# A change to a kernel

A Trainium2 kernel in raw Bass. Each change is traced through the code before it is run; then its result is given, and at the end why.

## The inputs

From the reference program:

~~~python
D_MODEL = 1024
BATCH = 1
SEQ = 256
DEPTH = 1
GRID_W = 64
N_MEM = 256
EPS = 1e-6
ATT_HEADS = 8
ATT_KV_HEADS = 2
ATT_HEAD_DIM = 64
ATT_WIDTH = ATT_HEADS * ATT_HEAD_DIM
KV_WIDTH = ATT_KV_HEADS * ATT_HEAD_DIM
ROPE_THETA = 10000.0
Q_BLOCK = 128
SGU_GROUPS = 4
SGU_WIDTH = 512
SGU_GROUP_CH = SGU_WIDTH // SGU_GROUPS
SGU_CHUNK = 128
IN_COLS = ATT_WIDTH + 2 * KV_WIDTH + 2 * SGU_WIDTH + 2 * D_MODEL
X_HEADS = 4
X_HEAD_DIM = 128
X_WIDTH = X_HEADS * X_HEAD_DIM
N_GROUPS = 4
EXPERTS_PER_GROUP = 4
N_EXPERTS = N_GROUPS * EXPERTS_PER_GROUP
TOP_K = 2
D_EXPERT = 512
DEPTH_2 = 2
N_MIXERS = 4
HEADS_PER_GROUP = 4
GROUP_WIDTH = D_MODEL // N_MIXERS
HD = GROUP_WIDTH // HEADS_PER_GROUP
MIX_WIDTH = N_MIXERS * GROUP_WIDTH
NSA_HEADS = HEADS_PER_GROUP
NSA_CMP_LEN = 32
NSA_CMP_STRIDE = 16
NSA_CMP_HIDDEN = 4 * HD
NSA_SEL_LEN = 64
NSA_TOPK = 16
NSA_WINDOW = 512
DIFF_HEADS = HEADS_PER_GROUP
DIFF_QK_DIM = HD // 2
DIFF_V_DIM = HD
GLA_HEADS = HEADS_PER_GROUP
HG_DK = HD
def setup_inputs(seed=0):
    out = dict(first_inputs(seed))
    for name, value in second_inputs(seed + 1).items():
        if name != "x":
            out[name + "_2"] = value
    return out
def setup_inputs(seed=0):
    import zlib
    import numpy as np
    out = dict(_drawn_inputs(seed))
    spreads = {}
    factors = {'nsa_qk_gain_2': 3.591,
     'diff_qk_gain_2': 3.562,
     'gla_norm_2': 2.947,
     'hgrn_norm_2': 3.634,
     'ple_norm_2': 19.249,
     'diff_lambda_2': 2.776,
     'diff_norm_2': 4.055}
    for name, (base, spread) in spreads.items():
        noise = np.random.default_rng([zlib.crc32(name.encode()), seed]).standard_normal(out[name].shape)
        drawn = base * np.exp(spread * noise) if base else spread * noise
        out[name] = __import__('jax').numpy.asarray(drawn.astype(out[name].dtype))
    for name, factor in factors.items():
        out[name] = (out[name] * factor).astype(out[name].dtype)
    return out
~~~

## The kernel

This version passes the check below. Parts that the changes do not touch are left out, as marked.

~~~python
from contextlib import ExitStack, contextmanager
import math
import numpy as np
import concourse.bass as bass
from concourse import mybir
F32 = mybir.dt.float32
F32R = mybir.dt.float32r
ALU = mybir.AluOpType
ACT = mybir.ActivationFunctionType
AXX = mybir.AxisListType.X
P = 128
SEQ = 256
# ... lines 13 to 27 left out
MH = 4
# ... lines 29 to 83 left out
class Signal:
    def __init__(self, sem):
        self.sem, self.total, self.base = sem, 0, 0
    def inc(self, ins, by=1):
        ins.then_inc(self.sem, by)
        self.total += by
        return ins
    def at(self, k):
        return self.base + k
# ... lines 93 to 107 left out
def build(nc, ctx, A, consts_dram, const_cols, out):
# ... lines 109 to 122 left out
    def stage():
        for s in signals.values():
            s.base = s.total
# ... lines 126 to 140 left out
    psum = ctx.enter_context(nc.psum_tensor("psum", [P, 8 * BANK], F32))
    def bank(b, n=1):
# ... lines 143 to 183 left out
    class Experts:
        def __init__(self, gate, up, down, n_experts, n_chunks):
            self.gate, self.up, self.down, self.E, self.C = gate, up, down, n_experts, n_chunks
            self.steps = n_experts * n_chunks
            self.n0 = ws.count
# ... lines 189 to 191 left out
            ws.count = self.n0 - 4 + 12 * self.steps
# ... lines 193 to 199 left out
        def number(self, k, i, cur=True):
            if not cur:
                k -= 8
            return (self.n0 + k, 0) if isinstance(i, int) and i == 0 else (self.n0 - 4 + k, i)
# ... lines 204 to 247 left out
                    N_EXP2, FF_STEPS)
        stream_matrix(A["ple_w_proj_2"][i])
        stream_matrix(A["ple_w_gate_2"][i])
    RAW, FINE = ws.RAW, ws.FINE
    params_loaded = S("params_loaded")
    arrived = [ctx.enter_context(nc.semaphore(f"piece_in_raw_slot{s}")) for s in range(RAW)]
    hi_ready, lo_ready, used = (ctx.enter_context(nc.semaphore(n)) for n in
                                ("piece_hi_ready", "piece_lo_ready", "pieces_used"))
    def count_after(num, off=1):
        return num[1] * 12 + (num[0] + off)
    def raw_view(buf, slots, num, a, width):
        w = buf[:, num[0] % slots, :].rearrange("p (a n) -> p a n", a=a)
        return w if width * a == 1024 else w[:, :, 0:width]
    def then_registers(e):
        e.sem_inc(passed_waits, 1)
    def load_piece(sp, num, src, a, width):
        if not (isinstance(num[1], int) and num[0] + 12 * num[1] < RAW):
            sp.wait_ge(lo_ready, count_after(num, 1 - RAW))
            if not isinstance(num[1], int):
                then_registers(sp)
        sp.dma_start(raw_view(ring, RAW, num, a, width), src).then_inc(arrived[num[0] % RAW], 16)
    def make_hi(e, num, a=2, width=FF):
        e.wait_ge(arrived[num[0] % RAW], num[1] * 16 + 16 * (num[0] // RAW + 1))
        if not (isinstance(num[1], int) and num[0] + 12 * num[1] < FINE):
            e.wait_ge(used, count_after(num, 1 - FINE))
        sc.activation(raw_view(ring_hi, FINE, num, a, width), raw_view(ring, RAW, num, a, width), ACT.Copy) \
            .then_inc(hi_ready, 1)
    def make_lo(e, num, a=2, width=FF):
        e.wait_ge(hi_ready, count_after(num))
        v.tensor_tensor(raw_view(ring_lo, FINE, num, a, width), raw_view(ring, RAW, num, a, width),
                        raw_view(ring_hi, FINE, num, a, width).bitcast(F32), ALU.subtract).then_inc(lo_ready, 1)
    def make_his(e, pcs):
        for p in pcs:
            make_hi(e, (p.n, 0), p.a, p.width)
    def make_los(e, pcs):
        for p in pcs:
            make_lo(e, (p.n, 0), p.a, p.width)
    def not_early(pcs):
        return [p for p in pcs if not p.early]
    def three_passes(out_, lhsT, rhs, start, stop):
        pe.matmul(out_, lhsT[0], rhs[0], start=start, stop=False)
        pe.matmul(out_, lhsT[0], rhs[1], start=False, stop=False)
        return pe.matmul(out_, lhsT[1], rhs[0], start=False, stop=stop)
    passed_waits = ctx.enter_context(nc.semaphore("passed_waits"))
    to_load, to_take = list(ws.items), list(ws.items)
    taken = [0]
    def take(n):
        got = [to_take.pop(0) for _ in range(n)]
        taken[0] = got[-1].n + 1
        return got
    def take_early():
        got = [p for p in to_take[:ws.AHEAD] if isinstance(p, Piece)]
        for p in got:
            p.early = True
            taken[0] = p.n + 1
        return got
    def issue_loads(sp):
        while to_load and isinstance(to_load[0], Piece) and to_load[0].n + 1 - RAW <= taken[0]:
            p = to_load.pop(0)
            load_piece(sp, (p.n, 0), p.src, p.a, p.width)
    def sync_stage(block):
        @block.sync
        def _(sp):
            issue_loads(sp)
    def transposes(jobs, width, dst, scale=None):
        done, free_v, free_s = S("transposed"), S("bank_copied_dve"), S("bank_copied_act")
        split = isinstance(dst, tuple)
        groups = [list(range(i, min(i + 4, len(jobs)))) for i in range(0, len(jobs), 4)]
        assert len(groups) <= 8
        with stage() as block:
            sync_stage(block)
            @block.tensor
            def _(e):
                for g, group in enumerate(groups):
                    for m, n in enumerate(group):
                        last = pe.transpose(psum[0:width, g * BANK + m * P:g * BANK + (m + 1) * P], jobs[n], ident)
                    done.inc(last)
            def source(g, n0, a, b):
                return psum[0:width, g * BANK + a - n0:g * BANK + b - n0]
            def parts(group):
# ... lines 328 to 339 stand in the diff
                                last = v.tensor_tensor(dst[1][:, a:b], source(g, n0, a, b), hi, ALU.subtract)
                            else:
                                last = v.scalar_tensor_tensor(out=dst[1][:, a:b], in0=source(g, n0, a, b), scalar=k,
                                                              in1=hi, op0=ALU.mult, op1=ALU.subtract)
                        free_v.inc(last)
                    elif g % 2 == 0:
                        e.wait_ge(done.sem, done.at(g + 1))
                        free_v.inc(v.tensor_copy(dst[:, n0:todo[-1][1]], source(g, n0, n0, todo[-1][1])))
# ... lines 348 to 354 stand in the diff
                    for a, b, k in todo:
                        to = dst[0] if split else dst
                        last = sc.activation(to[:, a:b], source(g, n0, a, b), ACT.Copy, scale=1.0 if k is None else k)
                    free_s.inc(last)
    def row_rms(block, src, rinv, junk, ss, rms):
        sq, rms_done = S("squares_summed"), S("rms_done")
        @block.scalar
        def _(e):
            for h in range(HALVES):
                sq.inc(sc.activation(junk[:, h, :], src[:, h, :], ACT.Square, accum_out=ss[:, h:h + 1]))
            e.wait_ge(sq.sem, sq.at(HALVES))
            rms_done.inc(sc.activation(rms, ss, ACT.Sqrt, scale=1.0 / D, bias=eps))
    def flat(pair):
        return tuple(t[:].rearrange("p k n -> p (k n)") for t in pair)
    def normed_T(src, gain, dst, xn=None):
        with ExitStack() as st:
            if xn is None:
                xn = tmp(st, "xn", [P, HALVES, D])
            ss, rms, rinv = (tmp(st, n, [P, HALVES]) for n in ("ss", "rms", "rinv"))
            dve = S("dve_chain")
            with stage() as block:
                sync_stage(block)
                row_rms(block, src, rinv, xn, ss[:], rms[:])
                rms_done = S("rms_done")
                @block.vector
                def _(e):
                    e.wait_ge(rms_done.sem, rms_done.at(1))
                    dve.inc(v.reciprocal(rinv[:], rms[:]))
                    e.wait_ge(dve.sem, dve.total)
                    for h in range(HALVES):
                        dve.inc(v.tensor_scalar(xn[:, h, :], src[:, h, :], rinv[:, h:h + 1], None, ALU.mult))
            transposes([xn[:, h, k * P:(k + 1) * P] for k in range(KT) for h in range(HALVES)], P,
                       flat(dst), scale=gain[:])
    def product(lhsT, kt, cols, copy_to=None, add_to=None):
        chunks = [(c, min(FF, cols - c)) for c in range(0, cols, FF)]
        per = kt // 2
        got = take(per * len(chunks))
        of_chunk = [got[n * per:(n + 1) * per] for n in range(len(chunks))]
        to_split = [not_early(c) for c in of_chunk] + [take_early()]
        free_v, free_s = S("bank_copied_dve"), S("bank_copied_act")
        with stage() as block:
            sync_stage(block)
            @block.tensor
            def _(e):
                for n, (c, width) in enumerate(chunks):
                    if n >= 4:
                        e.wait_ge(free_v.sem, free_v.at(n - 3))
                        if add_to is None:
                            e.wait_ge(free_s.sem, free_s.at(n - 3))
                    for q, p in enumerate(of_chunk[n]):
                        e.wait_ge(lo_ready, p.n + 1)
                        w = [raw_view(r, FINE, (p.n, 0), 2, width) for r in (ring_hi, ring_lo)]
                        for a in range(2):
                            k = 2 * q + a
                            for h in range(HALVES):
                                last = three_passes(bank((2 * n + h) % 8)[:, 0:width],
                                                    [x_[:, k, h * P:(h + 1) * P] for x_ in lhsT], [w_[:, a, :] for w_ in w],
                                                    k == 0, k == kt - 1)
                        last.then_inc(used, 1)
            @block.vector
            def _(e):
                make_los(e, to_split[0])
                for n, (c, width) in enumerate(chunks):
                    make_los(e, to_split[n + 1])
                    e.wait_ge(used, of_chunk[n][-1].n + 1)
                    if add_to is None:
                        free_v.inc(v.tensor_copy(copy_to[:, 0, c:c + width], bank(2 * n % 8)[:, 0:width]))
                    else:
                        for h in range(HALVES):
                            to = add_to[:, h, c:c + width]
                            last = v.tensor_tensor(to, to, bank((2 * n + h) % 8)[:, 0:width], ALU.add)
                        free_v.inc(last)
            @block.scalar
            def _(e):
                make_his(e, to_split[0])
                for n, (c, width) in enumerate(chunks):
                    make_his(e, to_split[n + 1])
                    if add_to is None:
                        e.wait_ge(used, of_chunk[n][-1].n + 1)
                        free_s.inc(sc.activation(copy_to[:, 1, c:c + width], bank((2 * n + 1) % 8)[:, 0:width], ACT.Copy))
    def product_T(rhsT, dst):
        got = take(KT // 2)
        to_split = not_early(got) + take_early()
        copied = S("bank_copied_dve")
        with stage() as block:
            sync_stage(block)
            @block.tensor
            def _(e):
                for q, p in enumerate(got):
# ... lines 444 to 455 left out
            def _(e):
                make_los(e, to_split)
                e.wait_ge(used, got[-1].n + 1)
                copied.inc(v.tensor_copy(dst[:], psum[:, 0:4 * BANK].rearrange("p (j n) -> p j n", j=4)[:, :, 0:SEQ]))
    def last_bc(ap, n):
        return ap.unsqueeze(len(ap.shape)).to_broadcast([*ap.shape, n])
    def row_bc(ap, groups):
        for _ in groups:
            ap = ap.unsqueeze(1)
        return ap.to_broadcast([P, *groups, ap.shape[-1]])
    def group_norms(items):
        dve, act, sums, roots = S("dve_chain"), S("act_chain"), S("group_sums"), S("group_roots")
        with ExitStack() as st:
# ... lines 469 to 472 left out
            with stage() as block:
                sync_stage(block)
                @block.vector
                def _(e):
                    for (src, _, _, _), q in zip(items, sq):
                        dve.inc(v.tensor_tensor(q[:], src, src, ALU.mult))
                    e.wait_ge(dve.sem, dve.total)
                    for q, s_ in zip(sq, ss):
                        sums.inc(v.tensor_reduce(s_[:], q[:], AXX, ALU.add))
                    for i, (src, dst, gain, d) in enumerate(items):
                        e.wait_ge(roots.sem, roots.at(i + 1))
                        dve.inc(v.reciprocal(ss[i][:], rt[i][:]))
                        e.wait_ge(dve.sem, dve.total)
                        dve.inc(v.tensor_tensor(dst, src, last_bc(ss[i][:], d), ALU.mult))
                        e.wait_ge(dve.sem, dve.total)
                        dve.inc(v.tensor_tensor(dst, dst, row_bc(gain, [HALVES, n[i]]), ALU.mult))
                @block.scalar
                def _(e):
                    for i, (_, _, _, d) in enumerate(items):
                        e.wait_ge(sums.sem, sums.at(i + 1))
                        roots.inc(sc.activation(rt[i][:], ss[i][:], ACT.Sqrt, scale=1.0 / d, bias=eps))
    def attend(jobs, scale):
# ... lines 495 to 499 left out
        for j in jobs:
            j["nh"], j["tiles"], j["rows"] = len(j["heads"]), (j["keys"] + P - 1) // P, min(P, j["keys"])
            total = j["nh"] * j["tiles"]
            j["groups"] = [(a, min(a + 4, total)) for a in range(0, total, 4)]
            n_kept += "keep" in j
            j["kept"], j["pT0"] = n_kept, n_pT
            n_pT += len(j["groups"])
            n_pT_s += len(j["groups"]) == 2
            j["pT_s"] = n_pT_s
        with ExitStack() as st:
# ... lines 510 to 523 left out
            with stage() as block:
                sync_stage(block)
                @block.tensor
                def _(e):
                    def score(m):
# ... lines 529 to 533 left out
                        for h, (qT, kT, _) in enumerate(j["heads"]):
# ... lines 535 to 538 left out
                    for m in range(len(jobs)):
# ... lines 540 to 544 left out
                        for a, b in j["groups"]:
# ... lines 546 to 551 left out
                        if len(j["groups"]) == 2:
                            e.wait_ge(pT_s.sem, pT_s.at(j["pT_s"]))
                        for h, (_, _, vals) in enumerate(j["heads"]):
# ... lines 555 to 559 left out
                def _(e):
                    step = make_step(e)
                    def shift(m):
# ... lines 563 to 567 left out
                        if "mask" in j:
                            step(v.scalar_tensor_tensor(out=E, in0=s_, scalar=scale, in1=row_bc(j["mask"], [j["nh"]]),
                                                        op0=ALU.mult, op1=ALU.add))
                        else:
                            step(v.tensor_scalar(E, s_, scale, None, ALU.mult))
# ... lines 573 to 576 left out
                    for m in range(len(jobs)):
# ... lines 578 to 582 left out
                        a, b = j["groups"][0]
# ... lines 584 to 588 left out
                        if len(j["groups"]) == 2:
# ... lines 590 to 592 left out
                        if j.get("accumulate"):
                            O = O_[m % 2][:, 0:j["nh"] * j["dv"]].rearrange("p (h k) -> p h k", h=j["nh"])
                            step(v.tensor_tensor(O, o_, last_bc(ri, j["dv"]), ALU.mult))
                            step(v.tensor_tensor(j["dst"], j["dst"], O, ALU.add))
                        else:
                            step(v.tensor_tensor(j["dst"], o_, last_bc(ri, j["dv"]), ALU.mult))
                @block.scalar
                def _(e):
# ... lines 601 to 612 left out
                    for m in range(len(jobs)):
                        j, E, s_, PT, t_, o_ = views(m)
                        if len(j["groups"]) == 2:
                            a, b = j["groups"][1]
# ... lines 617 to 619 left out
    def dense_experts(group, combine, tag):
# ... lines 621 to 625 left out
        def programs(st):
# ... lines 627 to 629 left out
            def tensor(e):
                def body(i, cur, prev, done):
                    if cur:
                        for part, to in enumerate((G, U)):
# ... lines 634 to 663 left out
            def scalar(e):
                def body(i, cur, prev, done):
# ... lines 666 to 681 left out
                    if i is None:
                        make_his(e, group.next)
                group.iterations(e, body)
            def vector(e):
# ... lines 686 to 691 left out
                def body(i, cur, prev, done):
# ... lines 693 to 695 left out
                    if prev:
# ... lines 697 to 700 left out
                        v.tensor_tensor(h_lo[:], s_g[:], h_hi[:].bitcast(F32), ALU.subtract).then_inc(hid.sem, 1)
                    if one and ((prev and not prev[2]) or done == 0):
                        add_outputs(0)
                        e.wait_ge(y_out.sem, group.steps + y_out.at(0) if i is None else i + y_out.at(-1))
# ... lines 705 to 716 left out
                    if i is None:
# ... lines 718 to 722 left out
    def experts_sync(block, group):
        @block.sync
        def _(sp):
            issue_loads(sp)
            assert to_load.pop(0) is group
            def body(i, cur, prev, done):
# ... lines 729 to 733 left out
    def take_group():
        first = [to_take.pop(0) for _ in range(8)]
        group = to_take.pop(0)
        group.early = sum(p.early for p in first)
        for _ in range(4):
            last = to_take.pop(0)
        taken[0] = last.n + 1
        group.next = take_early()
# ... lines 742 to 756 left out
    def sparse_experts(group, xn, gain, tag):
# ... lines 758 to 765 left out
        end = group.n0 + 12 * group.steps
        def gathers(cur):
            return cur and cur[3] and not (C > 1 and isinstance(cur[0], int) and cur[0] == E - 1)
        def used_before(i):
            return end if i is None else count_after(group.number(0, i), 0)
        def programs(st):
# ... lines 772 to 779 left out
            def first_gather():
                d, g, c, h, l = (S(n) for n in ("first_dispatch", "first_gathered", "first_scaled", "first_hi", "first_lo"))
                with stage() as block:
# ... lines 783 to 788 left out
                    def _(e):
# ... lines 790 to 793 left out
                        l.inc(v.tensor_tensor(xg_lo[:], xg[:], xg_hi[:].bitcast(F32), ALU.subtract))
# ... lines 795 to 798 left out
            def tensor(e):
# ... lines 800 to 809 left out
                def body(i, cur, prev, done):
# ... lines 811 to 821 left out
                    if done is not None:
                        e.wait_ge(ret_p, done + 2)
# ... lines 824 to 828 left out
                    if done is not None:
                        e.wait_ge(ret_ok, done + 2)
                        e.wait_ge(y_ok, done + 2)
                        for h in range(HALVES):
                            for c in range(2):
                                to = bank((5 if h == 0 else 3) + c)
                                for m, y in enumerate((y_hi, y_lo)):
# ... lines 836 to 838 left out
                    if cur:
                        gate_or_up(1, range(2, 4), i)
                        if gathers(cur):
# ... lines 842 to 844 left out
                            elif done is not None:
                                e.wait_ge(added, done * 2 + 3)
                            gather_rows(xn, disp).then_inc(gathered, 1)
                    if prev:
                        e.wait_ge(hT_lo, i)
                        if done is not None:
                            e.wait_ge(added, done * 2 + 4)
# ... lines 852 to 861 left out
            def scalar(e):
                def body(i, cur, prev, done):
# ... lines 864 to 866 left out
                    if done is not None:
# ... lines 868 to 879 left out
                    if done is not None:
                        e.wait_ge(ret_t, done + 2)
# ... lines 882 to 889 left out
                    if i is None:
                        make_his(e, group.next)
                group.iterations(e, body)
            def vector(e):
                def body(i, cur, prev, done):
                    if done is not None:
                        make_dispatch(ret, done).then_inc(ret_p, 1)
# ... lines 897 to 899 left out
                    if done is not None:
                        e.wait_ge(y_hi_ok, done + 2)
                        v.tensor_tensor(y_lo[:], Y, y_hi[:].bitcast(F32), ALU.subtract).then_inc(y_ok, 1)
# ... lines 903 to 908 left out
                    if prev:
                        e.wait_ge(hT_hi, i)
                        v.tensor_tensor(h_lo[:].rearrange("p j s -> p (j s)"), bank(2),
                                        h_hi[:].rearrange("p j s -> p (j s)").bitcast(F32), ALU.subtract).then_inc(hT_lo, 1)
                        for k in (8, 9):
                            make_lo(e, group.number(k, i, cur), 1, 1024)
                    if done is not None:
                        col = slice(done + 1, done + 2) if isinstance(done, int) else bass.ds(done + 1, 1)
                        for h in range(HALVES):
                            e.wait_ge(scattered, done * 2 + 3 + h)
# ... lines 919 to 922 left out
                            e.wait_ge(added, done * 2 + 3 + h)
# ... lines 924 to 930 left out
                    if gathers(cur):
# ... lines 932 to 934 left out
                        v.tensor_tensor(xg_lo[:], xg[:], xg_hi[:].bitcast(F32), ALU.subtract).then_inc(xg_ok, 1)
                    if i is None:
# ... lines 937 to 945 left out
        group = take_group()
# ... lines 947 to 970 left out
    def all_tokens_experts(combine):
        group = take_group()
# ... lines 973 to 980 left out
        for s in counted:
            s.total += group.steps
    def route(jobs, finish):
        done = S("router_ready")
        with stage() as block:
            sync_stage(block)
            @block.tensor
            def _(e):
                for w, c, n in jobs:
                    for h in range(HALVES):
                        for k in range(KT):
                            for m, part in enumerate(xT):
                                last = pe.matmul(bank(h)[:, c:c + n], part[:, k, h * P:(h + 1) * P].bitcast(F32),
                                                 w[:, k, :], start=(k == 0 and m == 0), stop=(k == KT - 1 and m == 1))
                done.inc(last)
            finish(block, done)
    logits_psum = psum[:, 0:HALVES * BANK].rearrange("p (h c) -> p h c", h=HALVES)
    def make_step(e):
        dve = S("dve_chain")
        def step(ins, sig=dve):
            sig.inc(ins)
            e.wait_ge(sig.sem, sig.total)
# ... lines 1003 to 1010 left out
    def top_two_weights(e, step, scores, n, out_w, out_mask, t, other=None):
# ... lines 1012 to 1017 left out
        step(v.tensor_tensor(best2, best2, best1, ALU.subtract), diff_ready)
# ... lines 1019 to 1022 left out
        if other is not None:
# ... lines 1024 to 1028 left out
    def hybrid_mixers(layer, L2):
# ... lines 1030 to 1051 left out
        with stage() as block:
            @block.sync
            def _(sp):
                for dst, src in loads:
                    params_loaded.inc(sp.dma_start(dst[:], src), 16)
                params_loaded.inc(sp.dma_start(pos[:], A["nsa_cmp_pos_2"][layer]), 16)
                issue_loads(sp)
                sp.wait_ge(params_loaded.sem, params_loaded.total)
        normed_T(x, g_attn2[layer], xT)
        product(xT, KT, IN2_COLS, copy_to=u)
        def uc(name, lo=0, width=None):
            a, w = IN2[name]
            return u[:, :, a + lo:a + (w if width is None else lo + width)]
        def heads_of(ap, d):
            return ap.rearrange("p h (n d) -> p h n d", d=d)
        with ExitStack() as st:
# ... lines 1068 to 1106 left out
            with stage() as block:
                sync_stage(block)
                @block.vector
                def _(e):
# ... lines 1111 to 1118 left out
                    ready.inc(v.tensor_tensor(blocks_split[1][:], blocks[:], blocks_split[0][:].bitcast(F32), ALU.subtract))
# ... lines 1120 to 1137 left out
                def _(e):
# ... lines 1139 to 1145 left out
                    root.inc(sc.activation(crt[:], css[:], ACT.Sqrt, scale=1.0 / HD, bias=eps[0:N_CMP, :]))
                @block.tensor
                def _(e):
                    e.wait_ge(ready.sem, ready.at(3))
                    for q, p in enumerate(got):
# ... lines 1151 to 1172 left out
            for h in range(HALVES):
                dst = mix[:, h, 0:MH * HD].rearrange("p (n d) -> p n d", d=HD)
# ... lines 1175 to 1177 left out
                jobs.append(dict(heads=[(q, ckT[:], [ckv[:, 1, :]]) for q in qs], keys=N_CMP, dv=HD, dst=dst,
                                 weight=weight(0), mask=const("cmp_add")[:, h * N_CMP:(h + 1) * N_CMP],
                                 keep=const("cmp_mul")[:, h * N_CMP:(h + 1) * N_CMP]))
                for b, keys, vals in ((1, MH, "vs"), (2, MH + 1, "vw")):
                    n = (h + 1) * P
                    jobs.append(dict(heads=[(q, qT[:, keys, 0:n], [uc(vals)[:, k, :] for k in range(h + 1)]) for q in qs],
                                     keys=n, dv=HD, dst=dst, weight=weight(b), accumulate=True,
                                     mask=const("causal")[:, h * SEQ:h * SEQ + n]))
            attend(jobs, HD ** -0.5)
        with ExitStack() as st:
# ... lines 1188 to 1192 left out
            for src, dst in ((dq, dqT), (dk, dkT)):
                transposes([src[:, h, n, :] for n in range(n2) for h in range(HALVES)], DIFF_QK,
                           dst[:].rearrange("p n t -> p (n t)"))
            prod, dots = tmp(st, "lam_prod", [P, 2, DIFF_QK]), tmp(st, "lam_dots", [P, 2])
            dots_ready, exp_ready = S("group_sums"), S("exp_ready")
            with stage() as block:
                sync_stage(block)
                @block.vector
                def _(e):
# ... lines 1202 to 1206 left out
                    step(v.tensor_tensor(lam[:, 0:1], dots[:, 1:2], dots[:, 0:1], ALU.subtract))
# ... lines 1208 to 1216 left out
            attend([dict(heads=[(dqT[:, n, h * P:(h + 1) * P], dkT[:, n, 0:(h + 1) * P],
                                 [uc("dv", (n // 2) * HD, HD)[:, k, :] for k in range(h + 1)]) for n in range(n0, n0 + 4)],
                         keys=(h + 1) * P, dv=HD, dst=o8[:, h, n0:n0 + 4, :], weight=weight,
                         mask=const("causal")[:, h * SEQ:h * SEQ + (h + 1) * P])
                    for h in range(HALVES) for n0 in (0, 4)], DIFF_QK ** -0.5)
# ... lines 1222 to 1232 left out
        def linear_attention(q, k, log_g, vals, groups, dk, dst):
            nh = P // dk
            with ExitStack() as st:
# ... lines 1236 to 1242 left out
                for g in range(groups):
# ... lines 1244 to 1281 left out
                    with stage() as block:
                        sync_stage(block)
                        @block.tensor
                        def _(e):
# ... lines 1286 to 1298 left out
                            for m, (h, n) in enumerate(jobs):
# ... lines 1300 to 1304 left out
                                for s, l in enumerate(in_half):
# ... lines 1306 to 1315 left out
                        def _(e):
                            def take_out(m):
                                h, n = jobs[m]
                                e.wait_ge(o.sem, o.at(m + 1))
                                taken_o.inc(v.tensor_copy(dst[:, h, g * nh + n, :], bank(6 + m % 2)[:, 0:HD]))
                            for m, (h, n) in enumerate(jobs):
# ... lines 1322 to 1327 left out
                                e.wait_ge(masked.sem, masked.total)
                                sums.inc(v.tensor_reduce(summed[:, m % 2, :], pairs[:].rearrange("p l t -> p t l"),
                                                         AXX, ALU.add))
                                e.wait_ge(sums.sem, sums.total)
# ... lines 1332 to 1335 left out
                        def _(e):
                            for m, (h, n) in enumerate(jobs):
# ... lines 1338 to 1342 left out
        def gated_output(o, gain, gate_name, dst):
            sig, dve = S("gates_ready"), S("dve_chain")
            with ExitStack() as st:
                sg = tmp(st, "sg", [P, HALVES, MH * HD])
                group_norms([(o[:], heads_of(dst, HD), gain[:], HD)])
                with stage() as block:
# ... lines 1349 to 1353 left out
                    def _(e):
                        e.wait_ge(sig.sem, sig.at(1))
                        dve.inc(v.tensor_tensor(dst, dst, sg[:], ALU.mult))
        with ExitStack() as st:
# ... lines 1358 to 1361 left out
            with stage() as block:
# ... lines 1363 to 1380 left out
                def _(e):
                    act = S("act_chain")
                    e.wait_ge(abs_ready.sem, abs_ready.at(1))
                    act.inc(sc.activation(ab[:], ab[:], ACT.Exp, scale=-1.0))
                    e.wait_ge(act.sem, act.total)
                    log_ready.inc(sc.activation(ab[:], ab[:], ACT.Ln, scale=1.0, bias=const("all_ones")[:, 0:1]))
# ... lines 1387 to 1389 left out
        with ExitStack() as st:
# ... lines 1391 to 1395 left out
            with stage() as block:
                sync_stage(block)
                @block.scalar
                def _(e):
# ... lines 1400 to 1403 left out
                    sig.inc(sc.activation(k1[:], uc("rf"), ACT.Sigmoid, scale=-1.0))
# ... lines 1405 to 1407 left out
                def _(e):
                    step = make_step(e)
                    if layer:
                        step(v.tensor_tensor(top[:], hg_logits[:, 0, :], hg_logits[:, 1, :], ALU.max))
                        step(v.tensor_tensor(ex[:], hg_logits[:], row_bc(top[:], [LAYERS]), ALU.subtract), lb_ready)
# ... lines 1413 to 1432 left out
    with stage() as block:
        @block.sync
        def _(sp):
            for n, (dst, src) in enumerate(small):
                (params_loaded if n < 3 else rest_loaded).inc(sp.dma_start(dst, src), 16)
            issue_loads(sp)
            sp.wait_ge(params_loaded.sem, params_loaded.total)
# ... lines 1440 to 1473 left out
    with ExitStack() as L1:
# ... lines 1475 to 1477 left out
        def zc(name, lo=0, width=None):
            a, w = IN1[name]
            return z[:, :, a + lo:a + (w if width is None else lo + width)]
        y_att = tmp(L1, "y_att", [P, HALVES, D])
        with ExitStack() as st:
            qn, kn = (zc(n).rearrange("p h (n d) -> p h n d", d=HD) for n in ("q", "k"))
            with stage() as block:
                @block.sync
                def _(sp):
                    sp.wait_ge(rest_loaded.sem, rest_loaded.total)
# ... lines 1488 to 1492 left out
            with stage() as block:
                sync_stage(block)
                @block.vector
                def _(e):
                    step = make_step(e)
                    for src, dst, nh in ((qn, qr, ATT_HEADS), (kn, kr, ATT_KV)):
                        for h in range(HALVES):
                            x0, x1 = (src[:, h, :, :].rearrange("p n (d two) -> p n d two", two=2)[:, :, :, i] for i in range(2))
                            o0, o1 = (dst[:, h, :, :].rearrange("p n (d two) -> p n d two", two=2)[:, :, :, i] for i in range(2))
# ... lines 1502 to 1505 left out
                            step(v.tensor_tensor(o0, t1[:, 0:nh, :], t2[:, 0:nh, :], ALU.subtract))
# ... lines 1507 to 1516 left out
            attend([dict(heads=[(qT[:, n, h * P:(h + 1) * P], kT[:, g, :],
                                 [zc("v", g * HD, HD)[:, k, :] for k in range(HALVES)]) for n in range(4 * g, 4 * g + 4)],
                         keys=SEQ, dv=HD, dst=att[:, h, 4 * g:4 * g + 4, :])
# ... lines 1520 to 1526 left out
        with ExitStack() as st:
# ... lines 1528 to 1535 left out
            with stage() as block:
                @block.sync
                def _(sp):
                    for dst, src in ((sgu_ln_g[:], A["sgu_ln_g"][0].partition_broadcast(P)),
                                     (sgu_ln_b[:], A["sgu_ln_b"][0].partition_broadcast(P)),
                                     (w_sT[:], A["w_s"][0].rearrange("g q p -> q g p"))):
                        params_loaded.inc(sp.dma_start(dst, src), 16)
                    issue_loads(sp)
                @block.scalar
                def _(e):
# ... lines 1546 to 1548 left out
                    root.inc(sc.activation(rt[:], var[:], ACT.Sqrt, scale=1.0 / SGU_W, bias=eps))
                @block.vector
                def _(e):
# ... lines 1552 to 1555 left out
                    step(v.tensor_tensor(vn[:], vn[:], last_bc(mean[:], SGU_W), ALU.subtract))
# ... lines 1557 to 1605 left out
    with ExitStack() as st:
        mem = tmp(st, "mem", [P, HALVES, D])
        memT = tmp_split(st, "memT", [P, KT, SEQ])
        with stage() as block:
            @block.sync
            def _(sp):
                params_loaded.inc(sp.dma_start(mem[:], A["mem"][0].rearrange("(h p) d -> p h d", p=P)), 16)
                issue_loads(sp)
                sp.wait_ge(params_loaded.sem, params_loaded.total)
# ... lines 1615 to 1622 left out
        attend([dict(heads=[(cqT[:, n, h * P:(h + 1) * P], ckT[:, n, :],
                             [cv[:, k, n * X_HD:(n + 1) * X_HD] for k in range(HALVES)]) for n in range(n0, n0 + 2)],
                     keys=SEQ, dv=X_HD, dst=catt[:, h, n0:n0 + 2, :])
                for h in range(HALVES) for n0 in (0, 2)], X_HD ** -0.5)
# ... lines 1627 to 1633 left out
    with ExitStack() as st:
# ... lines 1635 to 1642 left out
        def finish(block, done):
# ... lines 1644 to 1646 left out
            def _(e):
                step = make_step(e)
                e.wait_ge(done.sem, done.at(1))
# ... lines 1650 to 1652 left out
                step(v.tensor_tensor(ge[:], gl[:], last_bc(gbest[:], N_GROUPS), ALU.subtract), gshift)
# ... lines 1654 to 1693 left out
    for layer in range(LAYERS):
# ... lines 1695 to 1703 left out
        else:
            with ExitStack() as st:
# ... lines 1706 to 1709 left out
                def finish(block, done):
                    diff_ready, diff_exp = S("top_two_difference"), S("top_two_exp")
                    @block.vector
                    def _(e):
                        step = make_step(e)
                        e.wait_ge(done.sem, done.at(1))
# ... lines 1716 to 1724 left out
        with ExitStack() as st:
            pr = tmp(st, "pr", [P, HALVES, PLE])
            with stage() as block:
                @block.sync
                def _(sp):
                    params_loaded.inc(sp.dma_start(pr[:], A["p_2"][layer, 0].rearrange("(h p) d -> p h d", p=P)), 16)
                    issue_loads(sp)
                    sp.wait_ge(params_loaded.sem, params_loaded.total)
# ... lines 1733 to 1752 left out
    with stage() as block:
        @block.sync
        def _(sp):
            stored.inc(sp.dma_start(out[0].rearrange("(h p) d -> p h d", p=P), x[:]), 16)
            sp.wait_ge(stored.sem, stored.total)
# ... lines 1758 to 1766 left out
def kernel(**inputs):
# ... lines 1768 to 1773 left out
    for name in _INS:
# ... lines 1775 to 1777 left out
        elif name == "nsa_cmp_pos_2":
            a = a.reshape(LAYERS, 2, CMP_LEN // 2, 2, HD).transpose(0, 3, 4, 1, 2).reshape(LAYERS, P, 2, CMP_LEN // 2)
        elif name in _LAST_TWO_SWAPPED:
# ... lines 1781 to 1791 left out
~~~

## The check

Each version is built for the chip and then run in the instruction-level simulator with its race detector on. The run must end, and the outputs must be finite and agree with the reference within bounds. A version can fail by a data race, a semaphore race, a deadlock, NaN or inf, wrong values, a read of memory that it has not written, or a refusal by the build. The simulator fills memory that was never written with NaN and refuses most reads of bytes that still belong to an earlier tile.

## Change 1, to the kernel above

~~~diff
--- before.py
+++ after.py
@@ -328,12 +328,23 @@
                 n0, n1 = group[0] * P, (group[-1] + 1) * P
                 return n0, [(n0, n1, None)] if scale is None else \
                     [(a, a + 2 * P, scale[:, a // (2 * P):a // (2 * P) + 1]) for a in range(n0, n1, 2 * P)]
+            order = list(enumerate(groups))
+            own = len(groups) - 1 if split and len(groups) >= 4 else None
+            if own is not None:
+                order[-2:] = order[:-3:-1]
             @block.vector
             def _(e):
-                for g, group in enumerate(groups):
+                for g, group in order:
                     n0, todo = parts(group)
+                    if g == own:
+                        e.wait_ge(done.sem, done.at(g + 1))
+                        for a, b, k in todo:
+                            free_v.inc(v.tensor_scalar(dst[0][:, a:b], source(g, n0, a, b), 1.0 if k is None else k,
+                                                       None, ALU.mult))
+                        e.wait_ge(free_v.sem, free_v.total)
+                    elif split:
+                        e.wait_ge(free_s.sem, free_s.at(g + 1))
                     if split:
-                        e.wait_ge(free_s.sem, free_s.at(g + 1))
                         for a, b, k in todo:
                             hi = dst[0][:, a:b].bitcast(F32)
                             if k is None:
@@ -348,7 +359,7 @@
             @block.scalar
             def _(e):
                 for g, group in enumerate(groups):
-                    if not split and g % 2 == 0:
+                    if g == own or (not split and g % 2 == 0):
                         continue
                     n0, todo = parts(group)
                     e.wait_ge(done.sem, done.at(g + 1))
~~~

### Trace

**Step 1. The diff, hunk by hunk.**
- Hunk 1a: adds `order`, a list of `(g, group)`, and `own`, which is the last group's index when `dst` is a tuple and there are at least four groups. The last two entries of `order` are then exchanged.
- Hunk 1b: VectorE walks `order`. For `g == own` it waits on `done`, writes `dst[0]` from PSUM bank `own` with `tensor_scalar`, raises `free_v` once per part, and waits for `free_v.total`. The `free_s` wait moves into `elif split`.
- Hunk 2: ScalarE also skips `g == own`, so `free_s` gets one increment fewer.

**Step 2. The slice.** What does `order[-2:] = order[:-3:-1]` give? With 16 jobs, as `normed_T` builds from `KT` = 1024/128 = 8 and two halves, `groups` is [0..3], [4..7], [8..11], [12..15], so `len(groups)` is 4 and `own` is 3. `order[:-3:-1]` walks from the end down to, but not including, index 1: entries 3 and 2. VectorE's order is 0, 1, 3, 2. With eight groups it is 0..5, 7, 6. Every group appears once. For `own is None` the list stays plain, and `g == own` compares an integer with None and is false.

**Step 3. The control flow for each kind of call.** Non-split: `g == own` is false and `elif split` is false, `if split` is false, and the untouched `elif g % 2 == 0` still takes even groups. ScalarE's condition becomes `g == own or (not split and g % 2 == 0)`, which equals the old one there. Split with fewer than four groups: `elif split` waits on `free_s.at(g + 1)` and the lo loop follows, as before. Only the split case with four or more groups differs.

**Step 4. The `free_s` count.** ScalarE no longer increments for the last group; can VectorE still be waiting for that value? Take four groups with base B. ScalarE handles 0, 1, 2 and brings `free_s` to B+1, B+2, B+3. VectorE waits B+1 for g=0, B+2 for g=1, nothing on `free_s` for g=3, and B+3 for g=2. The skipped group is the highest index, so no earlier index shifts. The value B+4 is never asked for. Later stages start from `s.base = s.total`, and the `total` of `free_s` is advanced only by actual `inc` calls, so the smaller count carries through to `product`'s `free_s.at(n - 3)` correctly.

**Step 5. The `free_v` count.** Let base be V. g=0 raises to V+1, g=1 to V+2. For g=3 with a scale, `parts` cuts n0 = 1536, n1 = 2048 into (1536, 1792) with column 6 and (1792, 2048) with column 7, so two `tensor_scalar` increments give V+4. The wait is `free_v.total`, read when VectorE's program is traced. Could another engine have altered that total? In this function only VectorE's program calls `free_v.inc`; the total there is exactly V+4, all from earlier instructions on the same queue. The lo loop then brings V+5, and g=2 brings V+6. Unscaled, there is one part: V+3, then V+4, V+5. No line in `transposes` waits on `free_v` from another engine, so the extra increments mislead nobody in the stage; `product` uses `free_v.at`, counted from the new base.

**Step 6. The read of hi after VectorE's own write.** The Trainium skill's VectorE page warns that a same-engine read after a write is not made safe by the DRAIN and needs a semaphore. The lo loop reads `dst[0][:, a:b].bitcast(F32)` right after `tensor_scalar` wrote it. The added `e.wait_ge(free_v.sem, free_v.total)` includes both parts' increments, attached to the writes themselves, so both have landed before the first subtract.

**Step 7. PSUM banks.** VectorE reads bank 3 for the hi part and the lo part; ScalarE meanwhile may be reading bank 2. PSUM collisions are per bank and quadrant, so different banks are clean. Can PE still be writing bank 3? `done.at(4)` is raised by the last transpose of group 3, and the skill states that matmuls complete in program order, so all transposes are finished. Can ScalarE touch bank 3? Its loop now executes `continue` for g=3. For g=2, VectorE reads bank 2 after `free_s.at(3)`, which ScalarE's last read of that bank raises. Each bank has one reader at a time.

**Step 8. Deadlock.** PE's printed loop has no wait. ScalarE waits only on `done`. VectorE waits on `done`, `free_s` and its own earlier increments. The graph has no cycle, and putting g=3 before g=2 does not withhold anything from ScalarE.

**Step 9. Operand rules.** `v.tensor_scalar(dst[0][:, a:b], source(...), k, None, ALU.mult)`: one PSUM tensor input, SBUF output, a `[P, 1]` pointer scalar or 1.0. `normed_T` uses the same argument form. Partitions agree: `source` takes `0:width`, and the scaled call passes width P for the gain. The subsequent subtract has one PSUM and one SBUF tensor input, so the two-SBUF-input quadrant rule does not apply, nor the limit of one PSUM input.

**Step 10. Does hi still get rounded?** ScalarE's Copy rounded on writing `dst[0]`; does VectorE? The declaration of the pair is left out, but the `.bitcast(F32)` on the hi read shows a tile of another 4-byte dtype, presumably `F32R`. VectorE already writes `dst[1]`, which `route` also bitcasts to F32, so VectorE output in that dtype is exercised. The Trainium skill does not say how the F32R write rounds. Any difference between the engines in rounding is taken up by lo, since it subtracts the stored hi from the same product; only a VectorE write without rounding would leave lo empty. No printed line suggests that.

**Step 11. The stage's edges.** Now VectorE, not ScalarE, writes the last quarter of `dst[0]`. The stage body is left out. `product`'s PE waits only on `lo_ready` before reading `xT`, with nothing on `free_v` or `free_s`, and the `lo_ready` count of a piece split early is raised before these transposes, so for the reads behind such a piece the stage boundary must order the engines; VectorE's lo writes read there rest on the same boundary. Against earlier PE readers of `dst`, VectorE's write stands behind `done`, raised by PE after them.

**Step 12. Weighing.** Counts, order, banks and operands close. The riskiest new access is the lo loop's read of VectorE's fresh hi, closed by `e.wait_ge(free_v.sem, free_v.total)`. The remaining doubt is F32R rounding on VectorE. The forecast is that the check is passed.

Verdict before the run: it passes the check (chance of passing: 91 in 100).

### Result

The version passed the check.

## Why change 1 passed

A near version failed with a data race:

~~~text
PsumBankConflict: PSUM bank conflict (core 0): DVE READ(psum) and the earlier Activation READ(psum) both use PSUM bank 1, partitions 0-31, and nothing orders them: the earlier instruction is Activation instruction #6 and engine DVE is only synchronized with Activation instructions through #5.
Prior Instruction I-178 : ACT Activation wait:S[transposed]>=2 out=[dt.float32r@xT_hi_set+512:[[2048, 128], [1, 256]]] in=[dt.float32@psum_set+512:[[4096, 128], [1, 256]], 0, dt.float32@c_g_mix_set+2:[[8, 128], [1, 1]], 0] func=ActivationFunctionType.Copy  update:S[bank_copied_act]++1
[cut]
~~~

From that version to this one:

~~~diff
--- before.py
+++ after.py
@@ -329,20 +329,21 @@
                 return n0, [(n0, n1, None)] if scale is None else \
                     [(a, a + 2 * P, scale[:, a // (2 * P):a // (2 * P) + 1]) for a in range(n0, n1, 2 * P)]
-            def by_vector(g, todo):
-                return split and scale is not None and g > 0 and len(todo) > 1
+            order = list(enumerate(groups))
+            own = len(groups) - 1 if split and len(groups) >= 4 else None
+            if own is not None:
+                order[-2:] = order[:-3:-1]
             @block.vector
             def _(e):
-                for g, group in enumerate(groups):
+                for g, group in order:
                     n0, todo = parts(group)
+                    if g == own:
+                        e.wait_ge(done.sem, done.at(g + 1))
+                        for a, b, k in todo:
+                            free_v.inc(v.tensor_scalar(dst[0][:, a:b], source(g, n0, a, b), 1.0 if k is None else k,
+                                                       None, ALU.mult))
+                        e.wait_ge(free_v.sem, free_v.total)
+                    elif split:
+                        e.wait_ge(free_s.sem, free_s.at(g + 1))
                     if split:
-                        if by_vector(g, todo):
-                            e.wait_ge(done.sem, done.at(g + 1))
-                            a, b, k = todo.pop()
-                            free_v.inc(v.tensor_scalar(dst[0][:, a:b], source(g, n0, a, b), k, None, ALU.mult))
-                            e.wait_ge(free_v.sem, free_v.total)
-                            free_v.inc(v.scalar_tensor_tensor(
-                                out=dst[1][:, a:b], in0=source(g, n0, a, b), scalar=k,
-                                in1=dst[0][:, a:b].bitcast(F32), op0=ALU.mult, op1=ALU.subtract))
-                        e.wait_ge(free_s.sem, free_s.at(g + 1))
                         for a, b, k in todo:
                             hi = dst[0][:, a:b].bitcast(F32)
@@ -359,9 +360,7 @@
             def _(e):
                 for g, group in enumerate(groups):
-                    if not split and g % 2 == 0:
+                    if g == own or (not split and g % 2 == 0):
                         continue
                     n0, todo = parts(group)
-                    if by_vector(g, todo):
-                        todo.pop()
                     e.wait_ge(done.sem, done.at(g + 1))
                     for a, b, k in todo:
~~~

The riskiest place is the last group's PSUM bank, which VectorE now reads without any `free_s` wait. It stays safe because ScalarE never reads it: `if g == own or (not split and g % 2 == 0): continue` gives the whole group, and so the whole bank, to VectorE. `e.wait_ge(done.sem, done.at(g + 1))` orders PE's writes first, and `elif split` keeps the `free_s` wait for every other bank.

The near version divided every bank after bank 0 in a scaled split call. For g=1 ScalarE kept the first half (the message shows `psum_set+512`, 256 columns, `S[transposed]>=2`). VectorE popped the other half and waited only on `done`, before `free_s.at(g + 1)`. The message names bank 1, both sides reads, and says VectorE was ordered only through Activation instruction #5, while the reader is #6. The DVE partner is not printed; it is likely the `tensor_scalar` after `todo.pop()`.

The message applies a rule that the skill's PSUM page states in full: two engines in one bank and quadrant collide, read against read and disjoint columns included. VectorE's fresh hi is safe to read because `e.wait_ge(free_v.sem, free_v.total)` waits for the writes' own increments.

The trace in hindsight. The forecast was right. Step 7 decided it: one reader at a time per bank, with `continue` removing ScalarE from bank 3. No step that the verdict rests on is found false. Step 11 is too broad: from n >= 4 the PE program of `product` also waits on `free_v`, and on `free_s` where `add_to` is None, but those waits come only after PE has read all of `xT` for n = 0, so its conclusion stands. Step 12 ranked the fresh hi as the riskiest access; the near version guarded that read too and failed on the bank. Recounted for four scaled groups: `free_v` V+1, V+2, V+4, V+5, V+6; `free_s` ends at B+3 and no wait asks for more.

Step 10 rested on a guess about the pair's dtype and rounding: the message prints `dt.float32r@xT_hi_set`, confirming the dtype, and the pass settles that values agree in the simulator; rounding on a chip was not run. Step 11 leaned on the left-out stage body; the pass shows the simulator found no race there.

To carry over. When work on PSUM is moved from one engine to another, check that each bank has one reading engine at a time, even for disjoint columns: give away a whole bank, or wait on the other reader's semaphore before the first read.
